# A change to a kernel

A Trainium2 kernel in Tile. Each change is traced through the code before it is run; then its result is given, and at the end why.

## The inputs

From the reference program:

~~~python
D_MODEL = 1024
BATCH = 1
SEQ = 512
DEPTH = 2
GRID_W = 64
CTX_LEN = 256
N_MIXERS = 3
EPS = 1e-6
POOL_WINDOWS = (2, 4, 8, 16)
POOL_GROUPS = 4
POOL_GW = D_MODEL // POOL_GROUPS
HEAD_DIM = 128
N_HEADS = D_MODEL // HEAD_DIM
N_KV_HEADS = N_HEADS // 2
QKV_WIDTH = (N_HEADS + 2 * N_KV_HEADS) * HEAD_DIM
ROPE_BASE = 10000.0
Q_BLOCK = 128
CHUNK = 128
GMLP_HALF = 2 * D_MODEL
GMLP_GROUPS = 8
GMLP_GW = GMLP_HALF // GMLP_GROUPS
D_FF = 4 * D_MODEL
kernel_name = "hybrid_pool_gqa_gmlp_dit_block"
_drawn_inputs = setup_inputs
def setup_inputs(seed: int = 0) -> dict:
    key = jax.random.key(seed)
    ks = jax.random.split(key, 24)
    f32 = jnp.float32
    D = D_MODEL
    nP, nA, nG = n_layers_of(0), n_layers_of(1), n_layers_of(2)
    def nrm(k, shape, s):
        return jax.random.normal(k, shape, f32) * s
    return {
        "x": nrm(ks[0], (BATCH, SEQ, D), 1.0),
        "c": nrm(ks[1], (BATCH, D), 1.0),
        "ctx": nrm(ks[2], (BATCH, CTX_LEN, D), 1.0),
        "c_ctx": nrm(ks[3], (D,), 1.0),
        "ada_w": nrm(ks[4], (DEPTH, D, 6 * D), 0.5 * D ** -0.5),
        "ada_b": nrm(ks[5], (DEPTH, 6 * D), 0.02),
        "norm_g": 1.0 + nrm(ks[6], (DEPTH, 2, D), 0.02),
        "mlp_w1": nrm(ks[7], (DEPTH, D, D_FF), D ** -0.5),
        "mlp_w2": nrm(ks[8], (DEPTH, D_FF, D), D_FF ** -0.5),
        "pool_w": nrm(ks[9], (nP, POOL_GROUPS, POOL_GW, POOL_GW), POOL_GW ** -0.5),
        "pool_scale": 1.0 + nrm(ks[10], (nP, D), 0.02),
        "attn_w_qkv": nrm(ks[11], (nA, D, QKV_WIDTH), D ** -0.5),
        "attn_w_o": nrm(ks[12], (nA, N_HEADS * HEAD_DIM, D), (N_HEADS * HEAD_DIM) ** -0.5),
        "attn_q_g": 1.0 + nrm(ks[13], (nA, HEAD_DIM), 0.02),
        "attn_k_g": 1.0 + nrm(ks[14], (nA, HEAD_DIM), 0.02),
        "gm_w_in": nrm(ks[15], (nG, D, 2 * GMLP_HALF), D ** -0.5),
        "gm_ln_g": 1.0 + nrm(ks[16], (nG, GMLP_HALF), 0.02),
        "gm_ln_b": nrm(ks[17], (nG, GMLP_HALF), 0.02),
        "gm_ws": nrm(ks[18], (nG, GMLP_GROUPS, CHUNK, CHUNK), CHUNK ** -0.5),
        "gm_bs": nrm(ks[19], (nG, GMLP_GROUPS, CHUNK), 0.02),
        "gm_w_out": nrm(ks[20], (nG, GMLP_HALF, D), GMLP_HALF ** -0.5),
        "final_g": 1.0 + nrm(ks[21], (D,), 0.02),
    }
def setup_inputs(seed=0):
    import zlib
    import numpy as np
    out = dict(_drawn_inputs(seed))
    spreads = {}
    factors = {'ctx': 5.938,
     'norm_g': 4.136,
     'pool_scale': 8.0,
     'attn_q_g': 26.809,
     'attn_k_g': 28.134,
     'final_g': 7.471}
    for name, (base, spread) in spreads.items():
        noise = np.random.default_rng([zlib.crc32(name.encode()), seed]).standard_normal(out[name].shape)
        drawn = base * np.exp(spread * noise) if base else spread * noise
        out[name] = __import__('jax').numpy.asarray(drawn.astype(out[name].dtype))
    for name, factor in factors.items():
        out[name] = (out[name] * factor).astype(out[name].dtype)
    return out
~~~

## The kernel

This version passes the check below. Lines that stand in the diff are not repeated here, as marked.

~~~python
import math
from contextlib import ExitStack
import concourse.bass as bass
import concourse.tile as tile
from concourse import mybir
from concourse._compat import with_exitstack
F32 = mybir.dt.float32
F32R = mybir.dt.float32r
AF = mybir.ActivationFunctionType
ALU = mybir.AluOpType
AX = mybir.AxisListType
P = 128
D = 1024
KT = D // P
SEQ = 512
CTX = 256
T = SEQ + CTX
FF = 4096
CH = 256
NCH = FF // CH
HD = 128
NH = 8
NKV = 4
EPS = 1e-6
WINDOWS = (2, 4, 8, 16)
PAD = 8
PADW = PAD + SEQ + PAD + CTX + PAD
LAT0 = PAD
CTX0 = PAD + SEQ + PAD
# ... lines 30 to 60 stand in the diff
        return new(aux, [P, 512], F32, "aux")
    def hilo(hi, lo, src, lo_eng=dve):
        act.activation(hi, src, AF.Copy)
        lo_eng.tensor_tensor(lo, src, hi.bitcast(F32), op=ALU.subtract)
    ident = const.tile([P, P], F32, tag="ident", name="ident")
    nc.sync.dma_start(ident, eye)
    pcol = const.tile([P, 8, KT], F32, tag="pcol", name="pcol")
# ... lines 68 to 76 stand in the diff
    nc.sync.dma_start(edges, edge)
    ones = const.tile([P, P], F32, tag="ones", name="ones")
    dve.memset(ones, 1.0)
    ones_r = const.tile([P, P], F32R, tag="ones_r", name="ones_r")
    act.activation(ones_r, ones, AF.Copy)
    neghalf = const.tile([P, 8], F32, tag="neghalf", name="neghalf")
    pool.memset(neghalf, -0.5)
    mod = [const.tile([P, 48, 2], F32, tag=f"mod{i}", name=f"mod{i}") for i in range(2)]
    am = [[const.tile([P, KT, 2], F32, tag=f"am{i}{j}", name=f"am{i}{j}") for j in range(2)] for i in range(2)]
    gp = const.tile([P, KT, 2], F32, tag="gp", name="gp")
    s_f = const.tile([P, KT, 4], F32, tag="s_f", name="s_f")
    cc = pcol[:, 6:8, :].rearrange("p s k -> p k s")
    th = new(sm, [P, KT, 2], F32, "sm16")
    act.activation(th, cc, AF.Tanh, scale=0.5)
    th2 = new(sm, [P, KT, 2], F32, "sm16")
# ... lines 92 to 101 stand in the diff
        raw = new(raws, [P, 1024], F32, "raw")
        nc.sync.dma_start(raw, src)
        hilo(t[:, 0], t[:, 1], raw, lo_eng)
        return t
    def a_scale(i, j, k0, k1):
        ns = 1 if i and j else 2
        g = pcol[:, 2 * i + j, k0:k1].unsqueeze(2).to_broadcast([P, k1 - k0, ns])
        s = (1 + 3 * j) * 8
        dve.scalar_tensor_tensor(am[i][j][:, k0:k1, :ns], mod[i][:, s + k0 : s + k1, :ns], 1.0, g, op0=ALU.add, op1=ALU.mult)
    def ada_done(i, b):
        k0 = 4 * (b % 2)
        if b // 2 in (1, 4):
            a_scale(i, b // 2 // 3, k0, k0 + 4)
        if i == 0 and b // 2 == 2:
            g = pcol[:, 4, k0 : k0 + 4].unsqueeze(2).to_broadcast([P, 4, 2])
            dve.tensor_tensor(gp[:, k0 : k0 + 4], mod[0][:, 16 + k0 : 20 + k0], g, op=ALU.mult)
    def ada0_block(b):
# ... lines 119 to 135 stand in the diff
        pt = ps_aux()
        for c in range(4):
            pe.transpose(pt[:, 4 * c : 4 * c + 4], row[:, c * P : c * P + P], ident[:4, :4])
        tmp = new(sm, [P, 4, 2], F32, "sm8")
        dve.tensor_reduce(tmp, pt[:, :16].rearrange("p (c s e) -> p c s e", c=4, s=2), axis=AX.X, op=ALU.add)
        bias = bcol[:, 0, 4 * b : 4 * b + 4].unsqueeze(2).to_broadcast([P, 4, 2])
        dve.tensor_tensor(mod[0][:, 4 * b : 4 * b + 4], tmp, bias, op=ALU.add)
# ... lines 143 to 155 stand in the diff
                        dve.tensor_scalar(acc[:, s], w, scal, None, op0=ALU.mult)
# ... lines 157 to 163 stand in the diff
            pe.matmul(ps, ones_r, r[:, 1], start=False, stop=True)
            dg = new(sc, [P, 4, P], F32, "sc")
            dve.tensor_tensor(dg, ps.rearrange("p (c q) -> p c q", c=4),
                              ident.unsqueeze(1).to_broadcast([P, 4, P]), op=ALU.mult)
            col = new(sm, [P, 4], F32, "sm8")
            dve.tensor_reduce(col, dg, axis=AX.X, op=ALU.add)
            dve.tensor_tensor(mod[1][:, 4 * b : 4 * b + 4, s], col, bcol[:, 1, 4 * b : 4 * b + 4], op=ALU.add)
        ada_done(1, b)
    def hs(k0, k1, c0, n):
# ... lines 173 to 193 stand in the diff
            pe.matmul(ps[:, i : i + 1], acc[:, i * P : i * P + P], ones[:, :1], start=True, stop=True)
        var = new(sm, [P, m], F32, "sm8")
        dve.tensor_scalar(var, ps[:, :m], 1.0 / D, EPS, op0=ALU.mult, op1=ALU.add)
        rr = new(sm, [P, m], F32, "sm8")
        pool.tensor_tensor(rr, var, neghalf[:, :m], op=ALU.pow)
        ps = ps_aux()
        for i in range(m):
            dg = new(sm, [P, P], F32, "dg")
# ... lines 202 to 217 stand in the diff
        dve.scalar_tensor_tensor(h, ps, gate[:, dt, s : s + 1], h, op0=ALU.mult, op1=ALU.add)
    def blocks_of(ranges):
        for c0, n in ranges:
            while n > 0:
# ... lines 222 to 246 stand in the diff
            for t in range(2):
                for wx in range(2):
                    lhs = ws[t][:, wx, dt * P : dt * P + P]
                    for ax in range(2 - wx):
                        for c0, n in blocks_of(ranges):
                            pe.matmul(ps[:, c0 : c0 + n], lhs, a[:, t, ax, c0 : c0 + n],
# ... lines 253 to 267 stand in the diff
                pa, pc = prev
                ws = [load_w(w2[i, 2 * pc + t]) for t in range(2)]
                if c < NCH:
                    m2_chunk(ws, pa, gate, [(0, total)])
                else:
                    for rng, after in last:
                        m2_chunk(ws, pa, gate, [rng])
# ... lines 275 to 294 stand in the diff
        for kk in range(2):
            k = 2 * g + kk
            for s, c0, n, p0 in segs:
                t = a[:, kk, p0 : p0 + n]
                dve.scalar_tensor_tensor(t, hs(k, k + 1, c0, n)[:, 0], am[0][0][:, k, s : s + 1], rb[:, c0 : c0 + n],
                                         op0=ALU.mult, op1=ALU.mult)
                act.activation(t, t, AF.Identity, bias=mod[0][:, k, s : s + 1])
        eng = pool if g == 3 else dve
        cur, free = a, [ping, buf[:, 1]]
        lo_, hi_ = 0, PADW
        for step in range(g + 1):
            nxt = free[step % 2]
            l, r = (1, 0) if step == 0 else (2 ** (step - 1), 2 ** (step - 1))
            lo_, hi_ = lo_ + l, hi_ - r
            eng.tensor_tensor(nxt[:, :, lo_:hi_], cur[:, :, lo_ - l : hi_ - l], cur[:, :, lo_ + r : hi_ + r], op=ALU.add)
            cur = nxt
        for s, c0, n, p0 in segs:
            for e in range(2):
                v = cur[:, :, p0 + e * (n - PAD) : p0 + e * (n - PAD) + PAD]
                pool.tensor_tensor(v, v, edges[:, g, e].unsqueeze(1).to_broadcast([P, 2, PAD]), op=ALU.mult)
# ... lines 315 to 321 stand in the diff
                for wx in range(2):
                    o = (g % 2) * 512 + kc * 256 + d * P
# ... lines 324 to 330 stand in the diff
    for b in (6, 8, 7, 9):
# ... lines 332 to 341 stand in the diff
            ada0_block(11)
# ... lines 343 to 485 stand in the diff
            for k in range(0, KT, 4):
                t = new(wp, [P, 4, n], F32, "w")
                for kk in range(4):
                    dve.scalar_tensor_tensor(t[:, kk], hs(k + kk, k + kk + 1, c0, n)[:, 0],
                                             pcol[:, 5, k + kk : k + kk + 1], rb[:, c0 : c0 + n],
# ... lines 491 to 498 stand in the diff
    return np.moveaxis(a.reshape(a.shape[:-1] + (a.shape[-1] // P, P)), -1, 0)
def arrays_of(inputs):
    import numpy as np
    x, ctx = np.asarray(inputs["x"])[0], np.asarray(inputs["ctx"])[0]
    xt = np.concatenate([x, ctx], 0).T.reshape(KT, P, T).transpose(1, 0, 2)
    ng = np.asarray(inputs["norm_g"])
    cols = np.stack([ng[0, 0], ng[0, 1], ng[1, 0], ng[1, 1], np.asarray(inputs["pool_scale"])[0],
                     np.asarray(inputs["final_g"]), np.asarray(inputs["c"])[0], np.asarray(inputs["c_ctx"])])
    adaw = np.asarray(inputs["ada_w"]).reshape(2, 4, 2, P, 12, 512).transpose(0, 4, 1, 3, 2, 5).reshape(2, 12, 4, P, 1024)
    w1 = np.asarray(inputs["mlp_w1"]).reshape(2, KT, P, FF // P, P).transpose(0, 3, 2, 1, 4).reshape(2, FF // P, P, D)
# ... lines 509 to 523 stand in the diff
    pos = np.arange(SEQ)
# ... lines 525 to 538 stand in the diff
    import concourse.bacc as bacc
    from concourse.bass_utils import run_bass_kernel_spmd
    nc = bacc.Bacc("TRN2", target_bir_lowering=False, num_devices=1)
    named, args = {}, []
    for i, a in enumerate(arrays_of(inputs)):
        named[f"in_{i}_dram"] = a
        args.append(nc.dram_tensor(f"in_{i}_dram", a.shape, F32, kind="ExternalInput").ap())
    args.append(nc.dram_tensor("out_0_dram", (P, KT, SEQ), F32, kind="ExternalOutput").ap())
    with tile.TileContext(nc) as tc:
        dit_block_kernel(tc, *args)
    r = run_bass_kernel_spmd(nc, [named], core_ids=[0])
    got = np.asarray(r.results[0]["out_0_dram"])
    return np.ascontiguousarray(got.transpose(2, 1, 0).reshape(1, SEQ, D))
~~~

## The check

Each version is built for the chip and then run in the instruction-level simulator with its race detector on. The run must end, and the outputs must be finite and agree with the reference within bounds. A version can fail by a data race, a semaphore race, a deadlock, NaN or inf, wrong values, a read of memory that it has not written, or a refusal by the build. The simulator fills memory that was never written with NaN and refuses most reads of bytes that still belong to an earlier tile. Tile gives a tile its slot at its first write; tiles of one tag take their slots in the order in which the code first writes them, while other ready work may be reordered; a deadlock over slots is found when the kernel is built. The race detector takes semaphore waits and drains, with what follows from them, as order. Queue order serves between TensorE's matmuls and transposes, except in the row-tile case below; on another engine it does not order a compute instruction's write after an earlier compute instruction's read, whatever the distance. It also counts as data races, when nothing orders them, two engines on one PSUM bank and 32-partition quadrant, reads included; two matmuls from different row tiles of one tiling mode into one bank and quadrant; and two Pool instructions in which different Q7 cores both read or both write the same 16 partitions, the cores being counted from each operand's start partition. A wait on an engine's compute instruction covers its earlier compute instructions. Most reads of SBUF or PSUM bytes last written under another tensor's name are refused, padding included.

## Change 1, to the kernel above

~~~diff
--- before.py
+++ after.py
@@ -30,31 +30,34 @@
 GRID_W = 64
 QKW = 3 * SEQ + CTX
 PASSES = ((0, 0), (0, 1), (1, 0))
-ADA_R = (0, 2, 3, 4, 6, 9, 10, 11)
+ADA_R = (0, 2, 1, 3, 10, 11)
 @with_exitstack
 def dit_block_kernel(ctx: ExitStack, tc: tile.TileContext, xT, cols, adab, adaw, w1, w2, wqkv, wo,
-                     poolw, gvec, rope, edge, eye, out):
+                     poolw, gvec, rope, edge, eye, perm, out):
     nc = tc.nc
     act, dve, pool, pe = nc.scalar, nc.vector, nc.gpsimd, nc.tensor
-    def sb(name, bufs):
-        return ctx.enter_context(tc.tile_pool(name=name, bufs=bufs))
-    const = sb("const", 1)
-    big = sb("big", 1)
-    wp = sb("wp", 4)
-    raws = sb("raws", 2)
-    ap_ = sb("ap", 2)
-    rp = sb("rp", 2)
-    qkp = sb("qkp", 2)
-    vp = sb("vp", 2)
-    op = sb("op", 2)
-    sc = sb("sc", 4)
-    sm = sb("sm", 4)
-    mm = ctx.enter_context(tc.tile_pool(name="mm", bufs=3, space=bass.MemoryType.PSUM))
-    aux = ctx.enter_context(tc.tile_pool(name="aux", bufs=2, space=bass.MemoryType.PSUM))
+    def sb(stack, name, bufs):
+        return stack.enter_context(tc.tile_pool(name=name, bufs=bufs))
+    def psum(stack, n_mm, n_aux):
+        return [stack.enter_context(tc.tile_pool(name=n, bufs=b, space=bass.MemoryType.PSUM))
+                for n, b in (("mm", n_mm), ("aux", n_aux))]
+    const = sb(ctx, "const", 1)
+    big = sb(ctx, "big", 1)
+    wp = sb(ctx, "wp", 4)
+    ap_ = sb(ctx, "ap", 2)
+    rp = sb(ctx, "rp", 2)
+    sc = sb(ctx, "sc", 4)
+    sm = sb(ctx, "sm", 4)
+    mc = sb(ctx, "mc", 2)
+    scope = ExitStack()
+    raws = sb(scope, "raws", 6)
+    pp = sb(scope, "pp", 1)
+    mm, aux = psum(scope, 3, 2)
     uid = [0]
-    def new(p, shape, dt, tag):
+    def new(p, shape, dt, tag, bufs=None):
         uid[0] += 1
-        return p.tile(shape, dt, tag=tag, name=f"{tag}{uid[0]}")
+        kw = {"bufs": bufs} if bufs else {}
+        return p.tile(shape, dt, tag=tag, name=f"{tag}{uid[0]}", **kw)
     def ps_mm():
         return new(mm, [P, 1024], F32, "mm")
     def ps_aux():
@@ -68,9 +71,6 @@
     nc.sync.dma_start(pcol, cols)
     h_lat = big.tile([P, KT, SEQ], F32, tag="h_lat", name="h_lat")
     h_ctx = big.tile([P, KT, CTX], F32, tag="h_ctx", name="h_ctx")
-    for k in range(0, KT, 4):
-        nc.sync.dma_start(h_lat[:, k : k + 4], xT[:, k : k + 4, :SEQ])
-        nc.sync.dma_start(h_ctx[:, k : k + 4], xT[:, k : k + 4, SEQ:])
     bcol = const.tile([P, 2, 48], F32, tag="bcol", name="bcol")
     nc.sync.dma_start(bcol, adab)
     edges = const.tile([P, 4, 2, PAD], F32, tag="edges", name="edges")
@@ -92,10 +92,10 @@
     dve.scalar_tensor_tensor(th2, th, 1.0, cc, op0=ALU.add, op1=ALU.mult)
     dve.memset(s_f, 0.0)
     dve.tensor_scalar(s_f[:, :, 0::2], th2, 0.5, None, op0=ALU.mult)
-    s_rt = new(op, [P, KT, P], F32R, "o")
-    s_z = new(op, [P, KT, P], F32, "o")
+    s_rt = new(pp, [P, KT, P], F32R, "s_rt")
+    s_z = new(sm, [P, P], F32, "dg")
     dve.memset(s_z, 0.0)
-    dve.tensor_copy(s_rt, s_z)
+    dve.tensor_copy(s_rt, s_z.unsqueeze(1).to_broadcast([P, KT, P]))
     hilo(s_rt[:, :, 0:4:2], s_rt[:, :, 1:4:2], s_f[:, :, 0::2])
     def load_w(src, lo_eng=dve):
         t = new(wp, [P, 2, 1024], F32R, "w")
@@ -119,17 +119,17 @@
         ps = ps_mm()
         if b in ADA_R:
             for u in range(4):
-                t = load_w(adaw[0, b, u], pool)
+                t = load_w(adaw[0, b, u])
                 for kk in range(2):
                     for x in range(2):
                         pe.matmul(ps[:, :512], s_rt[:, 2 * u + kk], t[:, x, kk * 512 : kk * 512 + 512],
                                   start=u + kk + x == 0, stop=u + kk + x == 5)
         else:
-            for u in range(2):
-                t = new(ap_, [P, 2, 1024], F32, "act")
-                nc.sync.dma_start(t, adaw[0, b, 2 * u : 2 * u + 2].rearrange("u p c -> p u c"))
-                for kk in range(4):
-                    pe.matmul(ps[:4, :512], s_f[:, 4 * u + kk], t[:, kk // 2, (kk % 2) * 512 : (kk % 2) * 512 + 512],
+            for u in range(4):
+                t = new(raws, [P, 1024], F32, "raw")
+                nc.sync.dma_start(t, adaw[0, b, u])
+                for kk in range(2):
+                    pe.matmul(ps[:4, :512], s_f[:, 2 * u + kk], t[:, kk * 512 : kk * 512 + 512],
                               start=u + kk == 0, stop=u + kk == 4)
         row = new(sc, [4, 512], F32, "sc")
         act.activation(row, ps[:4, :512], AF.Copy)
@@ -143,13 +143,13 @@
         ada_done(0, b)
     def ada1_block(b):
         streams = (0, 1) if b < 4 else (0,)
-        acc = new(vp, [P, 2, 512], F32, "v")
-        for u in range(2):
-            t = new(qkp, [P, 2, 1024], F32, "qk")
-            nc.sync.dma_start(t, adaw[1, b, 2 * u : 2 * u + 2].rearrange("u p c -> p u c"))
-            for kk in range(4):
-                w = t[:, kk // 2, (kk % 2) * 512 : (kk % 2) * 512 + 512]
-                kt = 4 * u + kk
+        acc = new(pp, [P, 2, 512], F32, "acc")
+        for u in range(4):
+            t = new(raws, [P, 1024], F32, "raw")
+            nc.sync.dma_start(t, adaw[1, b, u])
+            for kk in range(2):
+                w = t[:, kk * 512 : kk * 512 + 512]
+                kt = 2 * u + kk
                 for s in streams:
                     scal = s_f[:, kt, 2 * s : 2 * s + 1]
                     if kt == 0:
@@ -157,7 +157,7 @@
                     else:
                         dve.scalar_tensor_tensor(acc[:, s], w, scal, acc[:, s], op0=ALU.mult, op1=ALU.add)
         for s in streams:
-            r = new(op, [P, 2, 512], F32R, "o")
+            r = new(pp, [P, 2, 512], F32R, "acc_r")
             hilo(r[:, 0], r[:, 1], acc[:, s])
             ps = ps_aux()
             pe.matmul(ps, ones_r, r[:, 0], start=True, stop=False)
@@ -173,21 +173,30 @@
         if c0 < SEQ:
             return h_lat[:, k0:k1, c0 : c0 + n]
         return h_ctx[:, k0:k1, c0 - SEQ : c0 - SEQ + n]
-    rb = const.tile([P, T], F32, tag="rb", name="rb")
+    rb = pp.tile([P, T], F32, tag="rb", name="rb")
+    def new_m(name, ctx_too=True):
+        parts = [[big.tile([P, KT, SEQ], F32R, tag=t, name=f"{name}_{t}") for t in ("m_hi", "m_lo")]]
+        if ctx_too:
+            parts.append([mc.tile([P, KT, CTX], F32R, tag="mc", name=f"{name}_c{i}") for i in range(2)])
+        return parts
+    def ms(m, x, k, c0, n):
+        s = 0 if c0 < SEQ else 1
+        return m[s][x][:, k, c0 - s * SEQ : c0 - s * SEQ + n]
     def rstd(c0, n):
         acc = new(sc, [P, n], F32, "sc")
         w = 512 // n
         for k in range(0, KT, w):
-            dst = acc if k == 0 and w == 1 else new(rp, [P, w, n], F32, "r")
-            act.activation(dst if w > 1 else (dst if dst is acc else dst[:, 0]), hs(k, k + w, c0, n) if w > 1 else hs(k, k + 1, c0, n)[:, 0], AF.Square)
-            if w > 1:
-                if k == 0:
-                    dve.tensor_tensor(acc, dst[:, 0], dst[:, 1], op=ALU.add)
-                else:
-                    dve.tensor_tensor(acc, acc, dst[:, 0], op=ALU.add)
-                    dve.tensor_tensor(acc, acc, dst[:, 1], op=ALU.add)
-            elif k:
-                dve.tensor_tensor(acc, acc, dst[:, 0], op=ALU.add)
+            if w == 1:
+                sq = acc if k == 0 else new(sc, [P, n], F32, "sc")
+                act.activation(sq, hs(k, k + 1, c0, n)[:, 0], AF.Square)
+                if k:
+                    dve.tensor_tensor(acc, acc, sq, op=ALU.add)
+            else:
+                sq = new(sc, [P, w, n], F32, "sc")
+                act.activation(sq, hs(k, k + w, c0, n), AF.Square)
+                for i in range(w):
+                    if k + i != 1:
+                        dve.tensor_tensor(acc, sq[:, 0] if k + i == 0 else acc, sq[:, max(i, k == 0)], op=ALU.add)
         m = n // P
         ps = ps_aux()
         for i in range(m):
@@ -202,16 +211,16 @@
             dve.tensor_scalar(dg, ident, rr[:, i : i + 1], None, op0=ALU.mult)
             pe.matmul(ps[:, i * P : i * P + P], ones, dg, start=True, stop=True)
         act.activation(rb[:, c0 : c0 + n], ps[:, :n], AF.Copy)
-    def modulated(i, j, c0, n, m_hi, m_lo):
+    def modulated(i, j, c0, n, m):
         s = 0 if c0 < SEQ else 1
         for k in range(KT):
             t = new(sc, [P, n], F32, "sc")
             dve.scalar_tensor_tensor(t, hs(k, k + 1, c0, n)[:, 0], am[i][j][:, k, s : s + 1], rb[:, c0 : c0 + n],
                                      op0=ALU.mult, op1=ALU.mult)
             b = mod[i][:, 24 * j + k, s : s + 1]
-            hi = m_hi[:, k, c0 : c0 + n]
+            hi = ms(m, 0, k, c0, n)
             act.activation(hi, t, AF.Identity, bias=b)
-            dve.scalar_tensor_tensor(m_lo[:, k, c0 : c0 + n], t, b, hi.bitcast(F32), op0=ALU.add, op1=ALU.subtract)
+            dve.scalar_tensor_tensor(ms(m, 1, k, c0, n), t, b, hi.bitcast(F32), op0=ALU.add, op1=ALU.subtract)
     def add_gated(dt, ps, gate, c0, n):
         s = 0 if c0 < SEQ else 1
         h = hs(dt, dt + 1, c0, n)[:, 0]
@@ -222,25 +231,25 @@
                 k = min(n, 512 - c0 % 512)
                 yield c0, k
                 c0, n = c0 + k, n - k
-    def m1_tile(w, t, a, m_hi, m_lo, groups):
-        ps = ps_mm()
+    def m1_chunk(ws, a, m, groups):
+        pss = [ps_mm() for _ in ws]
         for ranges in groups:
-            for k in range(KT):
-                for wx in range(2):
-                    lhs = w[:, wx, k * P : k * P + P]
-                    for ax in range(2 - wx):
-                        for c0, n in blocks_of(ranges):
-                            pe.matmul(ps[:, c0 : c0 + n], lhs, (m_hi, m_lo)[ax][:, k, c0 : c0 + n],
-                                      start=k + wx + ax == 0, stop=k == KT - 1 and wx == 1)
-        n0 = min(c for rs in groups for c, _ in rs)
-        n1 = max(c + n for rs in groups for c, n in rs)
-        r = new(rp, [P, T], F32, "r")
-        rr = r[:, n0:n1]
-        act.activation(rr, ps[:, n0:n1], AF.Relu)
-        hi = a[:, t, 0, n0:n1]
-        act.activation(hi, rr, AF.Square)
-        dve.tensor_tensor(rr, rr, rr, op=ALU.mult)
-        dve.tensor_tensor(a[:, t, 1, n0:n1], rr, hi.bitcast(F32), op=ALU.subtract)
+            for w, ps in zip(ws, pss):
+                for k in range(KT):
+                    for wx in range(2):
+                        lhs = w[:, wx, k * P : k * P + P]
+                        for ax in range(2 - wx):
+                            for c0, n in blocks_of(ranges):
+                                pe.matmul(ps[:, c0 : c0 + n], lhs, ms(m, ax, k, c0, n),
+                                          start=k + wx + ax == 0, stop=k == KT - 1 and wx == 1)
+        n = max(c + n for rs in groups for c, n in rs)
+        for t, ps in enumerate(pss):
+            r = new(rp, [P, T], F32, "r")[:, :n]
+            act.activation(r, ps[:, :n], AF.Relu)
+            hi = a[:, t, 0, :n]
+            act.activation(hi, r, AF.Square)
+            act.activation(r, r, AF.Square)
+            dve.tensor_tensor(a[:, t, 1, :n], r, hi.bitcast(F32), op=ALU.subtract)
     def m2_chunk(ws, a, gate, ranges):
         for dt in range(KT):
             ps = ps_mm()
@@ -253,15 +262,17 @@
                                       start=t + wx + ax == 0, stop=t == 1 and wx == 1)
             for c0, n in blocks_of(ranges):
                 add_gated(dt, ps[:, c0 : c0 + n], gate, c0, n)
-    def mlp(i, m_hi, m_lo, total, last, first=None, between=None):
+    def mlp(i, m, total, last, first=None, between=None):
         gate = mod[i][:, 40:48]
         prev = None
         for c in range(NCH + 1):
             if c < NCH:
                 a = new(ap_, [P, 2, 2, T], F32R, "act")
-                for t in range(2):
-                    w = load_w(w1[i, 2 * c + t])
-                    m1_tile(w, t, a, m_hi, m_lo, first if c == 0 and first else [[(0, total)]])
+                if c == 0 and first:
+                    m1_chunk([load_w(w1[i, t]) for t in range(2)], a, m, first)
+                else:
+                    for t in range(2):
+                        m1_chunk([load_w(w1[i, 2 * c + t])], a[:, t : t + 1], m, [[(0, total)]])
                 if between:
                     between(c)
             if prev is not None:
@@ -275,20 +286,24 @@
                         after()
             if c < NCH:
                 prev = (a, c)
-    m_hi = big.tile([P, KT, T], F32R, tag="m_hi", name="m_hi")
-    m_lo = big.tile([P, KT, T], F32R, tag="m_lo", name="m_lo")
-    for b in (0, 2, 1, 3):
+    m = new_m("p")
+    for b in (0, 2):
+        ada0_block(b)
+    for k in range(0, KT, 4):
+        nc.sync.dma_start(h_lat[:, k : k + 4], xT[:, k : k + 4, :SEQ])
+        nc.sync.dma_start(h_ctx[:, k : k + 4], xT[:, k : k + 4, SEQ:])
+    for b in (1, 3):
         ada0_block(b)
     rstd(0, SEQ)
     rstd(SEQ, CTX)
-    pws = [load_w(poolw[:, g * 1024 : g * 1024 + 1024], pool) for g in range(2)]
+    pws = [load_w(poolw[:, g * 1024 : g * 1024 + 1024]) for g in range(2)]
     for b in (4, 5):
         ada0_block(b)
     segs = ((0, 0, SEQ, LAT0), (1, SEQ, CTX, CTX0))
     for g in range(4):
         win = WINDOWS[g]
-        buf = new(qkp, [P, 2, 2, PADW], F32, "qk")
-        ping = new(vp, [P, 2, PADW], F32, "v")
+        buf = new(ap_, [P, 2, 2, PADW], F32, "act")
+        ping = new(pp, [P, 2, PADW], F32, "ping")
         a = buf[:, 0]
         for z in (0, PAD + SEQ, PADW - PAD):
             pool.memset(a[:, :, z : z + PAD], 0.0)
@@ -315,7 +330,7 @@
         for s, c0, n, p0 in segs:
             v = cur[:, :, p0 : p0 + n]
             dve.scalar_tensor_tensor(v, v, 1.0 / win, a[:, :, p0 : p0 + n], op0=ALU.mult, op1=ALU.subtract)
-            hilo(m_hi[:, 2 * g : 2 * g + 2, c0 : c0 + n], m_lo[:, 2 * g : 2 * g + 2, c0 : c0 + n], v)
+            hilo(ms(m, 0, slice(2 * g, 2 * g + 2), c0, n), ms(m, 1, slice(2 * g, 2 * g + 2), c0, n), v)
         for d in range(2):
             ps = ps_mm()
             for kc in range(2):
@@ -324,7 +339,7 @@
                     for ax in range(2 - wx):
                         for c0, n in blocks_of([(0, T)]):
                             pe.matmul(ps[:, c0 : c0 + n], pws[g // 2][:, wx, o : o + P],
-                                      (m_hi, m_lo)[ax][:, 2 * g + kc, c0 : c0 + n],
+                                      ms(m, ax, 2 * g + kc, c0, n),
                                       start=kc + wx + ax == 0, stop=kc == 1 and wx == 1)
             for s, c0, n, p0 in segs:
                 add_gated(2 * g + d, ps[:, c0 : c0 + n], gp, c0, n)
@@ -332,10 +347,9 @@
         ada0_block(b)
     rstd(SEQ, CTX)
     rstd(0, SEQ)
-    m_hi = big.tile([P, KT, T], F32R, tag="m_hi", name="m_hi1")
-    m_lo = big.tile([P, KT, T], F32R, tag="m_lo", name="m_lo1")
-    modulated(0, 1, 0, SEQ, m_hi, m_lo)
-    modulated(0, 1, SEQ, CTX, m_hi, m_lo)
+    m = new_m("m")
+    modulated(0, 1, 0, SEQ, m)
+    modulated(0, 1, SEQ, CTX, m)
     def between0(c):
         if c == 0:
             ada0_block(10)
@@ -343,143 +357,244 @@
         if 2 <= c < 14:
             ada1_block((0, 2, 1, 3, 4, 5, 6, 7, 8, 9, 10, 11)[c - 2])
     parts = {}
-    def pair(name, n):
+    def lazy_m(name, ctx_too):
         if name not in parts:
-            parts[name] = [big.tile([P, KT, n], F32R, tag=t, name=f"{name}_{t}") for t in ("m_hi", "m_lo")]
+            parts[name] = new_m(name, ctx_too)
         return parts[name]
     def to_attn(c0, n):
         def after():
             rstd(c0, n)
-            modulated(1, 0, c0, n, *pair("a", T))
+            modulated(1, 0, c0, n, lazy_m("a", True))
         return after
     last = [((SEQ, CTX), to_attn(SEQ, CTX)), ((0, 256), to_attn(0, 256)), ((256, 256), to_attn(256, 256))]
-    mlp(0, m_hi, m_lo, T, last, between=between0)
-    a_hi, a_lo = pair("a", T)
-    tabs = big.tile([P, 2, 2, 4, HD], F32, tag="h_ctx", name="tabs")
-    gv = new(sc, [P, 4, HD], F32, "sc")
+    mlp(0, m, T, last, between=between0)
+    am_ = lazy_m("a", True)
+    scope.close()
+    scope = ExitStack()
+    raws = sb(scope, "raws", 2)
+    vp = sb(scope, "vp", 1)
+    kp = sb(scope, "kp", 2)
+    op = sb(scope, "op", 2)
+    mm, aux = psum(scope, 2, 4)
+    tabs = big.tile([P, 3, SEQ], F32, tag="h_ctx", name="tabs")
+    nc.sync.dma_start(tabs[:, :2], rope)
+    cos, sin, rb = tabs[:, 0], tabs[:, 1], tabs[:, 2]
+    kc = vp.tile([P, NKV, CTX], F32, tag="kc", name="kc")
+    flip = const.tile([P, P], F32, tag="flip", name="flip")
+    nc.sync.dma_start(flip, perm)
+    gv = const.tile([P, 4], F32, tag="gv", name="gv")
     nc.sync.dma_start(gv, gvec)
-    for cs in range(2):
-        raw = new(rp, [P, 4, HD], F32, "r")
-        nc.sync.dma_start(raw, rope[:, cs])
-        for qk in range(2):
-            dve.tensor_tensor(tabs[:, cs, qk], raw, gv[:, 2 * qk + cs].unsqueeze(1).to_broadcast([P, 4, HD]), op=ALU.mult)
-    kg = const.tile([P, HD], F32, tag="kg", name="kg")
-    dve.tensor_copy(kg, gv[:, 2])
-    def project(g):
-        ws = [load_w(wqkv[g, u]) for u in range(4)]
-        qk = new(qkp, [P, 2, QKW], F32R, "qk")
-        v = new(vp, [P, 2, 6, HD], F32R, "v")
-        for tt in (4, 5, 0, 1, 2, 3):
-            lat = tt < 4
-            nh = 3 if lat else 1
-            w0, n = (0, 512) if lat else (256, 256)
+    scale = HD ** -0.5
+    v = vp.tile([P, 2, 6, NKV * HD], F32R, tag="v", name="v")
+    wv = []
+    def load_v():
+        wv.extend(load_w(wqkv[3 * NKV + u]) for u in range(4))
+    def project_v(tts):
+        for tt in tts:
             ps = ps_aux()
             for k in range(KT):
                 for ax in range(2):
-                    lhs = (a_hi, a_lo)[ax][:, k, tt * P : tt * P + P]
+                    lhs = ms(am_, ax, k, tt * P, P)
                     for wx in range(2 - ax):
-                        o = (k % 2) * 512 + w0
-                        pe.matmul(ps[:, :n], lhs, ws[k // 2][:, wx, o : o + n],
+                        o = (k % 2) * 512
+                        pe.matmul(ps, lhs, wv[k // 2][:, wx, o : o + 512],
                                   start=k + ax + wx == 0, stop=k == KT - 1 and ax == 1)
-            qs = new(sc, [P, 3, HD], F32, "sc")
-            act.activation(qs[:, :nh], ps[:, : nh * HD].rearrange("p (h d) -> p h d", h=nh), AF.Copy)
-            hilo(v[:, 0, tt], v[:, 1, tt], ps[:, nh * HD : nh * HD + HD])
-            ss = new(sm, [P, 3], F32, "sm8")
-            t1 = new(sc, [P, 3, HD], F32, "sc")
-            for i in range(nh):
-                act.activation(t1[:, i], qs[:, i], AF.Square, accum_out=ss[:, i : i + 1])
-            var = new(sm, [P, 3], F32, "sm8")
-            dve.tensor_scalar(var[:, :nh], ss[:, :nh], 1.0 / HD, EPS, op0=ALU.mult, op1=ALU.add)
-            rr = new(sm, [P, 3], F32, "sm8")
-            pool.tensor_tensor(rr[:, :nh], var[:, :nh], neghalf[:, :nh], op=ALU.pow)
-            if lat:
-                t2 = new(sc, [P, 3, HD], F32, "sc")
-                for i in range(3):
-                    tb = tabs[:, :, 0 if i < 2 else 1, tt]
-                    r = rr[:, i : i + 1]
-                    dve.scalar_tensor_tensor(t1[:, i], qs[:, i], r, tb[:, 0], op0=ALU.mult, op1=ALU.mult)
-                    x = qs[:, i].rearrange("p (b h e) -> p b h e", b=2, h=2)
-                    y = t2[:, i].rearrange("p (b h e) -> p b h e", b=2, h=2)
-                    z = tb[:, 1].rearrange("p (b h e) -> p b h e", b=2, h=2)
-                    for hf in range(2):
-                        dve.scalar_tensor_tensor(y[:, :, hf], x[:, :, 1 - hf], r, z[:, :, hf], op0=ALU.mult, op1=ALU.mult)
-                dve.tensor_tensor(t1, t1, t2, op=ALU.add)
-            else:
-                dve.scalar_tensor_tensor(t1[:, 0], qs[:, 0], rr[:, :1], kg, op0=ALU.mult, op1=ALU.mult)
+            hilo(v[:, 0, tt], v[:, 1, tt], ps)
+    def rstd_cols(sq, n, ss, o):
+        for i in range(n):
+            pe.matmul(ss[:, o + i : o + i + 1], sq[:, i * P : i * P + P], ones[:, :1], start=True, stop=True)
+    def inv_rms(ss, n):
+        var = new(sm, [P, n], F32, "sm8")
+        dve.tensor_scalar(var, ss[:, :n], 1.0 / HD, EPS, op0=ALU.mult, op1=ALU.add)
+        rr = new(sm, [P, n], F32, "rr", 4)
+        pool.tensor_tensor(rr, var, neghalf[:, :n], op=ALU.pow)
+        return rr
+    def roped(x, ps, g):
+        t1 = new(sc, [P, SEQ], F32, "sc")
+        dve.scalar_tensor_tensor(t1, x, gv[:, g : g + 1], cos, op0=ALU.mult, op1=ALU.mult)
+        dve.scalar_tensor_tensor(x, ps, gv[:, g + 1 : g + 2], sin, op0=ALU.mult, op1=ALU.mult)
+        dve.tensor_tensor(t1, t1, x, op=ALU.add)
+        return t1
+    def project(w, ps, c0, n):
+        for k in range(KT):
+            for wx in range(2):
+                for ax in range(2 - wx):
+                    pe.matmul(ps[:, :n], w[:, wx, k * P : k * P + P], ms(am_, ax, k, c0, n),
+                              start=k + wx + ax == 0, stop=k == KT - 1 and wx == 1)
+    def q_steps(g, j, got):
+        w = load_w(wqkv[3 * g + j])
+        ps = ps_aux()
+        project(w, ps, 0, SEQ)
+        x = new(sc, [P, SEQ], F32, "sc")
+        act.activation(x, ps, AF.Copy)
+        sq = new(sc, [P, SEQ], F32, "sc")
+        act.activation(sq, ps, AF.Square)
+        yield
+        ps = ps_aux()
+        pe.matmul(ps, flip, x, start=True, stop=True)
+        ss = ps_aux()
+        rstd_cols(sq, 4, ss, 0)
+        t = roped(x, ps, 0)
+        rr = inv_rms(ss, 4)
+        if "q" not in got:
+            got["q"] = new(mc, [P, 2, 2, SEQ], F32R, "mc")
+        q = got["q"][:, j]
+        hilo(q[:, 0], q[:, 1], t)
+        sr = new(sm, [P, 2, 4], F32, "sr", 4)
+        dve.tensor_scalar(sr[:, 0], rr, scale, None, op0=ALU.mult)
+        dve.tensor_scalar(sr[:, 1], rr, -scale, None, op0=ALU.mult)
+        got[j] = (q, sr)
+    def spread(rr, n):
+        pr = ps_aux()
+        for i in range(n // P):
+            dg = new(sm, [P, P], F32, "dg")
+            dve.tensor_scalar(dg, ident, rr[:, i : i + 1], None, op0=ALU.mult)
+            pe.matmul(pr[:, i * P : i * P + P], ones, dg, start=True, stop=True)
+        return pr
+    def project_kc(g):
+        w = load_w(wqkv[3 * g + 2])
+        ps = ps_aux()
+        project(w, ps, SEQ, CTX)
+        x = new(sc, [P, 2, CTX], F32, "sc")
+        act.activation(x[:, 0], ps[:, :CTX], AF.Copy)
+        act.activation(x[:, 1], ps[:, :CTX], AF.Square)
+        yield
+        ss = ps_aux()
+        rstd_cols(x[:, 1], 2, ss, 0)
+        rr = inv_rms(ss, 2)
+        yield
+        pr = spread(rr, CTX)
+        dve.scalar_tensor_tensor(kc[:, g], x[:, 0], gv[:, 2:3], pr[:, :CTX], op0=ALU.mult, op1=ALU.mult)
+    def k_steps(g, got):
+        w = load_w(wqkv[3 * g + 2])
+        pl = ps_aux()
+        project(w, pl, 0, SEQ)
+        x = new(sc, [P, SEQ], F32, "sc")
+        act.activation(x, pl, AF.Copy)
+        sq = new(sc, [P, SEQ], F32, "sc")
+        act.activation(sq, pl, AF.Square)
+        yield
+        ps = ps_aux()
+        pe.matmul(ps, flip, x, start=True, stop=True)
+        ss = ps_aux()
+        rstd_cols(sq, 4, ss, 0)
+        t = roped(x, ps, 2)
+        rr = inv_rms(ss, 4)
+        yield
+        k = new(kp, [P, 2, T], F32R, "k")
+        hilo(k[:, 0, SEQ:], k[:, 1, SEQ:], kc[:, g])
+        pr = spread(rr, SEQ)
+        dve.tensor_tensor(t, t, pr, op=ALU.mult)
+        hilo(k[:, 0, :SEQ], k[:, 1, :SEQ], t)
+        got["k"] = k
+    def scores(g, i, got, st):
+        half, j, qq = i // 4, i // 2 % 2, i % 2
+        qt = 2 * half + qq
+        (q, sr), k = got[j], got["k"]
+        ps = ps_mm()
+        for n, (qx, kx) in enumerate(PASSES):
+            lhs = q[:, qx, qt * P : qt * P + P]
+            pe.matmul(ps[:, :SEQ], lhs, k[:, kx, :SEQ], start=n == 0, stop=n == 2)
+            pe.matmul(ps[:, SEQ:T], lhs, k[:, kx, SEQ:], start=n == 0, stop=n == 2)
+        mx = new(sm, [P, 1], F32, "mx")
+        dve.tensor_reduce(mx, ps[:, :T], axis=AX.X, op=ALU.max)
+        nb = new(sm, [P, 1], F32, "nb")
+        dve.tensor_tensor(nb, mx, sr[:, 1, qt : qt + 1], op=ALU.mult)
+        pr = new(rp, [P, T], F32, "r")
+        rs = new(sm, [P, 1], F32, "rs")
+        act.activation(pr, ps[:, :T], AF.Exp, scale=sr[:, 0, qt : qt + 1], bias=nb, accum_out=rs)
+        ri = new(sm, [P, 1], F32, "ri")
+        dve.reciprocal(ri, rs)
+        dve.tensor_scalar(pr, pr, ri, None, op0=ALU.mult)
+        st[i] = pr
+    def turn(g, i, st):
+        if i % 2 == 0:
+            st["pT"] = new(ap_, [P, 2, 6, 256], F32R, "act")
+        pT, pr, qq = st["pT"], st.pop(i), i % 2
+        for b in range(2):
             pt = ps_aux()
-            for i in range(nh):
-                pe.transpose(pt[:, i * P : i * P + P], t1[:, i], ident)
-            if lat:
-                src = pt[:, : 3 * P].rearrange("p (h d) -> p h d", h=3)
-                hi, lo = (qk[:, x, : 3 * SEQ].rearrange("p (h t) -> p h t", h=3)[:, :, tt * P : tt * P + P] for x in range(2))
-            else:
-                src = pt[:, :P]
-                hi, lo = (qk[:, x, 3 * SEQ + (tt - 4) * P : 3 * SEQ + (tt - 3) * P] for x in range(2))
-            hilo(hi, lo, src)
-        return qk, v
-    scale = HD ** -0.5
-    def attend(g, qk, v, ranges, after):
-        wos = [load_w(wo[2 * g + j]) for j in range(2)]
-        os_ = [new(op, [P, 2, SEQ], F32R, "o") for _ in range(2)]
-        k_lat = [qk[:, x, 2 * SEQ : 3 * SEQ] for x in range(2)]
-        k_ctx = [qk[:, x, 3 * SEQ :] for x in range(2)]
-        done = 0
-        for half in range(2):
+            for k in range(3):
+                o = (3 * b + k) * P
+                pe.transpose(pt[:, k * P : k * P + P], pr[:, o : o + P], ident)
+            hi, lo = (pT[:, x, 3 * b : 3 * b + 3, qq * P : qq * P + P] for x in range(2))
+            hilo(hi, lo, pt[:, : 3 * P].rearrange("p (k q) -> p k q", k=3))
+    def values(g, i, st):
+        j = i // 2 % 2
+        if j == 0:
+            st["o"] = new(op, [P, 2, 2, 256], F32R, "o")
+        o, pT = st["o"], st["pT"]
+        po = ps_aux()
+        for k in range(6):
+            for vx in range(2):
+                for px in range(2 - vx):
+                    pe.matmul(po[:, :256], v[:, vx, k, g * HD : g * HD + HD], pT[:, px, k],
+                              start=k + vx + px == 0, stop=k == 5 and vx == 1)
+        hilo(o[:, 0, j], o[:, 1, j], po[:, :256])
+    def out_steps(g, half, o, wos, after):
+        c0 = half * 256
+        for dt in range(KT):
+            ps = ps_aux()
             for j in range(2):
-                pT = new(ap_, [P, 2, 6, 256], F32R, "act")
-                for qq in range(2):
-                    qt = 2 * half + qq
-                    ps = ps_mm()
-                    for n, (qx, kx) in enumerate(PASSES):
-                        lhs = qk[:, qx, j * SEQ + qt * P : j * SEQ + qt * P + P]
-                        pe.matmul(ps[:, :SEQ], lhs, k_lat[kx], start=n == 0, stop=n == 2)
-                        pe.matmul(ps[:, SEQ:T], lhs, k_ctx[kx], start=n == 0, stop=n == 2)
-                    mx = new(sm, [P, 1], F32, "sm8")
-                    dve.tensor_reduce(mx, ps[:, :T], axis=AX.X, op=ALU.max)
-                    nb = new(sm, [P, 1], F32, "sm8")
-                    dve.tensor_scalar(nb, mx, -scale, None, op0=ALU.mult)
-                    pr = new(rp, [P, T], F32, "r")
-                    rs = new(sm, [P, 1], F32, "sm8")
-                    act.activation(pr, ps[:, :T], AF.Exp, scale=scale, bias=nb, accum_out=rs)
-                    ri = new(sm, [P, 1], F32, "sm8")
-                    dve.reciprocal(ri, rs)
-                    dve.tensor_scalar(pr, pr, ri, None, op0=ALU.mult)
-                    pt = ps_mm()
-                    for k in range(6):
-                        pe.transpose(pt[:, k * P : k * P + P], pr[:, k * P : k * P + P], ident)
-                    hilo(pT[:, 0, :, qq * P : qq * P + P], pT[:, 1, :, qq * P : qq * P + P],
-                         pt[:, :T].rearrange("p (k q) -> p k q", k=6))
-                po = ps_aux()
-                for k in range(6):
-                    for vx in range(2):
-                        for px in range(2 - vx):
-                            pe.matmul(po[:, :256], v[:, vx, k], pT[:, px, k], start=k + vx + px == 0,
-                                      stop=k == 5 and vx == 1)
-                cs = slice(half * 256, half * 256 + 256)
-                hilo(os_[j][:, 0, cs], os_[j][:, 1, cs], po[:, :256])
-            while done < len(ranges) and sum(ranges[done]) <= 256 * (half + 1):
-                c0, n = ranges[done]
-                for dt in range(KT):
-                    ps = ps_aux()
-                    for j in range(2):
-                        for wx in range(2):
-                            for ax in range(2 - wx):
-                                pe.matmul(ps[:, :n], wos[j][:, wx, dt * P : dt * P + P], os_[j][:, ax, c0 : c0 + n],
-                                          start=j + wx + ax == 0, stop=j == 1 and wx == 1)
-                    add_gated(dt, ps[:, :n], mod[1][:, 16:24], c0, n)
-                after(c0, n)
-                done += 1
+                for wx in range(2):
+                    for ax in range(2 - wx):
+                        pe.matmul(ps[:, :256], wos[j][:, wx, dt * P : dt * P + P], o[:, ax, j],
+                                  start=j + wx + ax == 0, stop=j == 1 and wx == 1)
+            add_gated(dt, ps[:, :256], mod[1][:, 16:24], c0, 256)
+            if dt % 3 == 2:
+                yield
+        after(c0, 256)
     def to_mlp(c0, n):
         rstd(c0, n)
-        modulated(1, 1, c0, n, *pair("m", SEQ))
-    nxt = project(0)
+        modulated(1, 1, c0, n, lazy_m("m2", False))
+    def run(steps):
+        for _ in steps:
+            pass
+    def step(steps):
+        while steps:
+            try:
+                next(steps[0])
+                return
+            except StopIteration:
+                steps.pop(0)
+    kcs = [project_kc(g) for g in range(NKV)]
+    for _ in range(3):
+        for x in kcs:
+            next(x, None)
+    load_v()
+    project_v((4, 5, 0, 1, 2, 3))
+    got = {}
+    run(k_steps(0, got))
+    run(q_steps(0, 0, got))
+    run(q_steps(0, 1, got))
+    st, late = {}, []
+    scores(0, 0, got, st)
     for g in range(NKV):
-        cur = nxt
+        nxt, fill = {}, []
         if g + 1 < NKV:
-            nxt = project(g + 1)
-            attend(g, *cur, [(0, SEQ)], lambda c0, n: None)
-        else:
-            attend(g, *cur, [(0, 256), (256, 256)], to_mlp)
+            fill = [k_steps(g + 1, nxt), q_steps(g + 1, 0, nxt), q_steps(g + 1, 1, nxt)]
+        for i in range(8):
+            if i < 7:
+                scores(g, i + 1, got, st)
+            elif g + 1 < NKV:
+                while fill:
+                    step(fill)
+                scores(g + 1, 0, nxt, st)
+            step(late)
+            step(fill)
+            if i == 1:
+                wos = [load_w(wo[2 * g + j]) for j in range(2)]
+            turn(g, i, st)
+            if i % 2:
+                values(g, i, st)
+            if i % 4 == 3:
+                late.append(out_steps(g, i // 4, st["o"], wos, to_mlp if g == NKV - 1 else lambda c0, n: None))
+        got = nxt
+    while late:
+        step(late)
+    scope.close()
+    scope = ExitStack()
+    raws = sb(scope, "raws", 6)
+    mm, aux = psum(scope, 3, 2)
     def finish(c0, n):
         def after():
             rstd(c0, n)
@@ -491,8 +606,9 @@
                                              op0=ALU.mult, op1=ALU.mult)
                 nc.sync.dma_start(out[:, k : k + 4, c0 : c0 + n], t)
         return after
-    mlp(1, *pair("m", SEQ), SEQ, [((0, 256), finish(0, 256)), ((256, 256), finish(256, 256))],
+    mlp(1, lazy_m("m2", False), SEQ, [((0, 256), finish(0, 256)), ((256, 256), finish(256, 256))],
         first=[[(0, 256)], [(256, 256)]])
+    scope.close()
 def _col(a):
     import numpy as np
     a = np.asarray(a)
@@ -509,15 +625,19 @@
     w2 = np.asarray(inputs["mlp_w2"]).reshape(2, FF // P, P, D)
     wq = np.asarray(inputs["attn_w_qkv"])[0]
     q, k, v = wq[:, :D], wq[:, D : D + NKV * HD], wq[:, D + NKV * HD :]
-    wg = np.stack([np.concatenate([q[:, g * 256 : g * 256 + 256], k[:, g * HD : g * HD + HD], v[:, g * HD : g * HD + HD]], 1)
-                   for g in range(NKV)])
-    wg = wg.reshape(NKV, 4, 2, P, 512).transpose(0, 1, 3, 2, 4).reshape(NKV, 4, P, 1024)
+    units = []
+    for g in range(NKV):
+        for w in (q[:, 2 * g * HD : (2 * g + 1) * HD], q[:, (2 * g + 1) * HD : (2 * g + 2) * HD], k[:, g * HD : g * HD + HD]):
+            units.append(w.reshape(KT, P, HD).transpose(1, 0, 2).reshape(P, D))
+    for u in range(4):
+        units.append(v[u * 256 : u * 256 + 256].reshape(2, P, 512).transpose(1, 0, 2).reshape(P, D))
+    wg = np.stack(units)
     wo = np.asarray(inputs["attn_w_o"])[0].reshape(NH, HD, D)
     pw = np.asarray(inputs["pool_w"])[0].reshape(4, 2, P, 256).transpose(2, 0, 1, 3).reshape(P, 2048)
     qg, kg = np.asarray(inputs["attn_q_g"])[0], np.asarray(inputs["attn_k_g"])[0]
     def swap(g):
         return g.reshape(2, 2, 32)[:, ::-1].reshape(HD)
-    gvec = np.broadcast_to(np.stack([qg, swap(qg), kg, swap(kg)]), (P, 4, HD))
+    gvec = np.stack([qg, swap(qg), kg, swap(kg)], 1)
     half = HD // 2
     f = np.float32
     inv = np.power(f(10000.0), -np.arange(0, half, 2, dtype=f) / f(half), dtype=f)
@@ -525,14 +645,16 @@
     ang = [(pos // GRID_W).astype(f)[:, None] * inv, (pos % GRID_W).astype(f)[:, None] * inv]
     cos = np.concatenate([np.cos(a) for a in ang for _ in range(2)], 1)
     sin = np.concatenate([s * np.sin(a) for a in ang for s in (f(-1), f(1))], 1)
-    rope = np.stack([cos, sin]).reshape(2, 4, P, HD).transpose(2, 0, 1, 3)
+    rope = np.stack([cos.T, sin.T], 1)
+    perm = np.zeros((P, P), f)
+    perm[np.arange(P), swap(np.arange(P))] = 1
     edge = np.ones((4, 2, PAD), f)
     for g, w in enumerate(WINDOWS):
         for i in range(PAD):
             edge[g, 0, i] = w / min(w, i + w // 2)
             edge[g, 1, i] = w / min(w, PAD - i + w // 2)
     edge = np.broadcast_to(edge, (P, 4, 2, PAD))
-    got = [xt, _col(cols), _col(inputs["ada_b"]), adaw, w1, w2, wg, wo, pw, gvec, rope, edge, np.eye(P, dtype=f)]
+    got = [xt, _col(cols), _col(inputs["ada_b"]), adaw, w1, w2, wg, wo, pw, gvec, rope, edge, np.eye(P, dtype=f), perm]
     return [np.ascontiguousarray(a, dtype=f) for a in got]
 def kernel(**inputs):
     import numpy as np
~~~

### Trace

1. Hunks in order.
- Pools: `raws` gets 6 bufs and `pp` is new, both under `scope`. `mc` is new, `qkp` is gone, and `new` takes `bufs`.
- The loads of `h_lat` and `h_ctx` move after ada blocks 0 and 2.
- `s_rt` moves to `pp`; `s_z` shrinks to [P,P] and is read by broadcast.
- `ada0_block` and `ada1_block` use four raw loads; `acc` and `acc_r` sit in `pp`.
- `rb` moves to `pp`; `new_m` and `ms` split latent and context; `rstd` takes its squares from `sc`.
- `m1_chunk` replaces `m1_tile`; the pooling buffers move to "act" and "ping".
- Attention is rewritten with generators, new scopes, PSUM of 2 mm + 4 aux, and `tabs` on tag "h_ctx".
- Host: new `wqkv` units, `gvec` [P,4], transposed `rope`, and `perm`.

2. Does SBUF fit in scope 1? KiB per partition:
- big: h_lat 16, h_ctx 8, m_hi 16, m_lo 16, total 56.
- wp 4×8 = 32; ap 2×12 = 24 (`buf` is 2·2·792·4 = 12672 B, so 2×12.4 = 24.75); rp 2×3 = 6; sc 4×2 = 8; mc 2×8 = 16.
- sm: about 2 for dg plus small tags, 3 to 4 in all. const: about 3.5.
- These outer pools come to about 150.5.
- raws 24; pp holds s_rt 4, acc 4, acc_r 4, rb 3, ping 6.2, total 21.2.

The sum is about 196, under the roughly 208 usable that the Trainium skill's SBUF page gives.

3. Scope 2: raws 8; vp holds kc 4 and v 2·6·512·4 = 24; kp 2×6 = 12; op 2×4 = 8. That is 56, for a total of about 206.5, which needs bytes.
- big 57344, wp 32768, ap 25344, rp 6144, sc 8192, mc 16384: 146176.
- Scope 2: 57344, running total 203520.
- const: ident, ones, ones_r, flip 2048; pcol 256; bcol 384; edges 256; mod 768; am 256; gp 64; s_f 128; neghalf 32; gv 32: 4224.
- sm: dg 2048; sm16 256; sm8, rr, sr, mx, nb, rs, ri 7×128 = 896: 3200.

The total is 210944, against about 212,800, so it fits by about 1,900 bytes. PSUM takes 2×2 + 4 = 8 banks, and 3×2 + 2 = 8 in the other scopes.

4. Do the `stop` constants matter? With u<4 and kk<2, `stop=u + kk == 4` now falls on the last matmul (3,1). The R path ends at 3+1+1 = 5, which matches. `start` holds only on the first trip in both.

5. `rstd` with n=256, w=2. At k=0, i=0: acc = sq0 + sq[max(0,True)=1]; i=1 is skipped. At k=2: sq[0], then sq[1], are added, so the sum is right. With w=1, each `sq` frees after its add while `acc` holds one of four "sc" slots.

6. Who writes `rb` after the scope closes? `cos, sin, rb = tabs[...]` rebinds it in the enclosing function, and the closures see the new value. Later `rstd(c0,256)` calls write columns below 512 before `modulated` and `finish` read them. `tabs` needs the "h_ctx" slot, whose last reader is `to_attn(SEQ, CTX)`, traced earlier. `tabs[:, :2]` matches `rope` at [128,2,512].

7. `lazy_m("a")` is first written in `to_attn(SEQ, CTX)`, after every m1 chunk has read `m`, so the mc and m_hi slots are free. The new "mc" use is `got["q"]`. Both slots hold a_c0 and a_c1 until `project_kc` and `project_v((4,5,...))` finish, and both come before `q_steps`. q(g+1) takes the slot of q(g−1), whose scores ended earlier. "m2" takes m_hi only in group 3, after the last projection.

8. The `kcs` loop. Trip 1: each of four generators writes `x` in "sc", which fills all 4 slots. Trip 2 uses only `ss` (aux), `var` and `rr`, and the four `rr` tiles fill `bufs=4`. Trip 3: `spread` uses dg and aux, then the final instruction reads `x` and frees it. No further "sc" tile is asked for, so no cycle forms. Each `ss` frees at `var`.

9. "sc" in attention: `k_steps` holds x and sq, then t1, which makes 3.
- Group g: i=0 runs k part 1 and i=1 runs k part 2; x and sq die there and t stays.
- i=2 runs k part 3 and reaches StopIteration; `step` pops it and runs q0 part 1.
- i=3 runs q0 part 2 and q1 part 1; i=4 runs q1 part 2.
- In group 3 `fill` is empty, so `rstd` has the pool alone.

At most 3 tiles are live.

10. "w" slots, 4 bufs. `wos(g)` loads at i=1.
- out_steps half 0 is appended at i=3 and stepped at i=4 (dt 0–2), i=5 (3–5) and i=6 (6, 7, after).
- Half 1 is appended at i=7 and runs at i=0, 1, 2 of the next group, so wos(g−1) is live until i=2.
- At i=0: wos(g−1) ×2 plus the k weight, freed after `project`.
- At i=1: wos(g) ×2 joins, so 4 slots are held.
- At i=2: `step(late)` traces the last reads of wos(g−1) before `step(fill)` loads the q0 weight. That load waits only on earlier-traced work.

`wos` is bound as an argument at the generator call, so the later rebinding is harmless. The tile "o" of half 1 lives to i=2 and the new "o" at i=1 takes the second slot. The one at i=5 follows its release.

11. "r" slots, 2 bufs. `scores(i+1)` writes while pr(i) waits for `turn(i)`, and pr(i−1) was consumed earlier in the trace. "sr" has 4 bufs for two groups × 2, and sr(g−1) is dead by then. `st[0]` for the next group is set at i=7, and `st.pop(7)` removes only key 7. `scores(g,i+1)` has j = (i+1)//2%2 and qt from half; `turn` uses qq = i%2 and `values` uses j = i//2%2, so the indices agree.

12. Arithmetic. `matmul(ps, flip, x)` gives out[m] = x[swap(m)], since `perm` is a symmetric involution. The gain `swap(g)[m]` and the signed `sin.T` match the earlier formula. The q rms is positive and folded into `scale=sr[:,0]`, with bias −max·rr·scale, so the exponent is ≤ 0 up to rounding. Context k gets its gain and rms without rope. The v tile index tt lines up with the k columns (latent 0–3, context 4–5), and `v[..., g*HD]` picks the head. In the v unit layout, row u·256 + kk·128 + p sits at column kk·512, which matches `wv[k//2]` and `o`.

13. Operands. Each DVE instruction with PSUM has one PSUM input, and GpSimd touches only `var`, `neghalf` and `rr`. The activation uses [P,1] scale and bias pointers. `rstd_cols` uses single-matmul groups in one bank; the Trainium skill's PSUM page states that `start` clears bits, not data. `scores` uses columns :512 and 512:768, which are separate banks. The PSUM pools reopened after `scope.close()` reuse banks, and their ordering rests on pool release in the builder, whose lines are not printed.

14. The final mlp with `first`: two `load_w` and two `pss` out of 3 mm slots. wos(3) holds two "w" slots only until its traced reads finish. Each ps takes two groups in bank 0, in turn; group 0 ends before group 1 starts, so its data stays. In `ada1_block`, `acc_r` with one buf is reused per stream after its matmuls.

15. No certain fault was found. The riskiest points are the SBUF margin of about 1,900 bytes in scope 2 and the q0 weight load at i=2 with four "w" slots held, which is closed by `step(late)` standing before `step(fill)`. The forecast is a pass, with a build refusal for space or a slot deadlock as the remaining risks.

Verdict before the run: it passes the check (chance of passing: 62 in 100).

### Result

The version passed the check.

## Why change 1 passed

A near version deadlocked:

~~~text
DeadlockException: Deadlock detected!
Tile r1321_8548 (needed by I-8549, InstActivation from kernel.py::190) is waiting for a slot of tag 'r' of pool 'rp' (bufs=2); all of that tag's slots are held by r1302_8450, r1315_8525.
If the tiles on a line above must be live at the same time, raise bufs= for their tag or give some of them another tag.
  line 668, in kernel: with tile.TileContext(nc) as tc:
~~~

From that version to this one:

~~~diff
--- before.py
+++ after.py
@@ -187,14 +187,15 @@
         w = 512 // n
         for k in range(0, KT, w):
-            dst = acc if k == 0 and w == 1 else new(rp, [P, w, n], F32, "r")
-            act.activation(dst if w > 1 else (dst if dst is acc else dst[:, 0]), hs(k, k + w, c0, n) if w > 1 else hs(k, k + 1, c0, n)[:, 0], AF.Square)
-            if w > 1:
-                if k == 0:
-                    dve.tensor_tensor(acc, dst[:, 0], dst[:, 1], op=ALU.add)
-                else:
-                    dve.tensor_tensor(acc, acc, dst[:, 0], op=ALU.add)
-                    dve.tensor_tensor(acc, acc, dst[:, 1], op=ALU.add)
-            elif k:
-                dve.tensor_tensor(acc, acc, dst[:, 0], op=ALU.add)
+            if w == 1:
+                sq = acc if k == 0 else new(sc, [P, n], F32, "sc")
+                act.activation(sq, hs(k, k + 1, c0, n)[:, 0], AF.Square)
+                if k:
+                    dve.tensor_tensor(acc, acc, sq, op=ALU.add)
+            else:
+                sq = new(sc, [P, w, n], F32, "sc")
+                act.activation(sq, hs(k, k + w, c0, n), AF.Square)
+                for i in range(w):
+                    if k + i != 1:
+                        dve.tensor_tensor(acc, sq[:, 0] if k + i == 0 else acc, sq[:, max(i, k == 0)], op=ALU.add)
         m = n // P
         ps = ps_aux()
~~~

The tightest place is tag "r" of `rp`, with `bufs=2` as the message states. The loop calls `scores(g, i + 1, got, st)` before `turn(g, i, st)`, so at `step(late)` two `pr` tiles are live: pr(i), whose transposes are traced later in `turn`, and pr(i+1). In group 3, half 0 of `out_steps` is appended at i=3 and ends at i=6 with `after(c0, 256)`, which runs `to_mlp` and `rstd(0, 256)` while pr(6) and pr(7) hold both slots.

The near version took its squares from `new(rp, [P, w, n], F32, "r")`. The message shows activation I-8549 waiting for tile r1321_8548, with the slots held by r1302_8450 and r1315_8525. The counter in `new` identifies them: 13 tiles are made from pr(6) to pr(7), and 6 from pr(7) to the first square of `rstd`, which matches 1302, 1315 and 1321. Their release needs `turn`, which stands behind that `rstd`; its `pt = ps_aux()` shares tag "aux" with the `ps = ps_aux()` of `rstd`, which is first written earlier in code order by matmuls that wait on the squares. The passing kernel had the same line, but its `after(c0, n)` came after the transposes of every earlier `pr`.

The rule, from the message: tiles of one tag live together must not exceed `bufs`. Here `sq = new(sc, [P, w, n], F32, "sc")` keeps it. `fill` is empty in group 3, so `acc` and the squares have four "sc" slots. That deadlock gave no program; this version on a chip is not run.

The trace in hindsight. Steps 9 and 11 decided it: `rstd` has "sc" alone in group 3, and two `pr` tiles fill "r". The trace never joined them or named a third "r" tile as the danger; step 15 ranked the "w" slots higher.

Step 3's figures stand: `th` is [P, KT, 2] fp32, 64 B a slot, so sm16 is 4×64 = 256, and under the 32 B padding that step 3 gave `gv` the seven small tags take 896. Step 13 is false as written in "GpSimd touches only `var`, `neghalf` and `rr`": that holds in attention, but in the pooling stage GpSimd also works on `buf`, `ping` and `edges`, all in SBUF.

Step 13 rested on pool release in unprinted builder lines; step 3 on an assumed 32 B padding of small tiles. The pass settles the space and slot doubts for the build only.

To carry over. When a change interleaves generators so that a producer runs one step ahead of its consumer, count the live tiles of each tag at every point where a deferred callback is traced. A helper called there must not take a tile from a tag whose slots the pipeline already fills if the release of those slots stands behind the helper's own work, as it did here through tag "aux".
